# A change to a kernel

A Trainium2 kernel in Tile for eight cores. Each change is traced through the code before it is run; then its result is given, and at the end why.

## The inputs

From the reference program:

~~~python
D_MODEL = 2048
BATCH = 1
SEQ = 256
DEPTH = 2
N_EVEN = (DEPTH + 1) // 2
N_ODD = DEPTH // 2
EPS = 1e-6
DA_WIDTH = D_MODEL // 2
DA_HEADS = 8
DA_HEAD_DIM = DA_WIDTH // DA_HEADS // 2
DA_V_DIM = 2 * DA_HEAD_DIM
ROPE_DIM = DA_HEAD_DIM // 4
ROPE_THETA = 500000.0
Q_BLOCK = 128
RW_WIDTH = D_MODEL // 2
RW_HEAD = 64
RW_HEADS = RW_WIDTH // RW_HEAD
DECAY_LORA = 64
AAA_LORA = 64
GATE_LORA = 32
RW_IN = 3 * RW_WIDTH + DECAY_LORA + AAA_LORA + GATE_LORA
RW_GN_EPS = 64e-5
EVEN_IN = 3 * DA_WIDTH + RW_IN
EVEN_OUT = DA_WIDTH + RW_WIDTH
HG_EXPAND = 128
HG_HEADS = D_MODEL // HG_EXPAND
HG_HEAD_DIM = D_MODEL // HG_HEADS
HG_CHUNK = 64
ODD_IN = 4 * D_MODEL
FFN_HIDDEN = -(-8 * D_MODEL // (3 * 256)) * 256
kernel_name = "hybrid_diffattn_rwkv7_hgrn2_swiglu"
_drawn_inputs = setup_float32
def setup_float32(seed: int = 0) -> dict:
    key = jax.random.key(0)
    ks = iter(list(jax.random.split(key, 32)))
    nrm = lambda shape, scale: jax.random.normal(next(ks), shape, jnp.float32) * scale
    gain = lambda shape: 1.0 + nrm(shape, 0.02)
    D = D_MODEL
    return {
        "x": nrm((BATCH, SEQ, D), 1.0),
        "attn_norm_g": gain((DEPTH, D)),
        "ffn_norm_g": gain((DEPTH, D)),
        "final_norm_g": gain((D,)),
        "even_w_in": nrm((N_EVEN, D, EVEN_IN), D ** -0.5),
        "even_w_out": nrm((N_EVEN, EVEN_OUT, D), EVEN_OUT ** -0.5),
        "da_lambda": nrm((N_EVEN, 4, DA_HEAD_DIM), 0.1),
        "da_subln_g": gain((N_EVEN, DA_V_DIM)),
        "rw_mu": jax.random.uniform(next(ks), (N_EVEN, RW_IN), jnp.float32),
        "rw_w0": jax.random.uniform(next(ks), (N_EVEN, RW_WIDTH), jnp.float32, minval=-6.5, maxval=-1.5),
        "rw_w_up": nrm((N_EVEN, DECAY_LORA, RW_WIDTH), 0.1 * DECAY_LORA ** -0.5),
        "rw_a0": nrm((N_EVEN, RW_WIDTH), 0.1),
        "rw_a_up": nrm((N_EVEN, AAA_LORA, RW_WIDTH), 0.5 * AAA_LORA ** -0.5),
        "rw_g_up": nrm((N_EVEN, GATE_LORA, RW_WIDTH), GATE_LORA ** -0.5),
        "rw_k_k": 0.85 + nrm((N_EVEN, RW_WIDTH), 0.02),
        "rw_k_a": gain((N_EVEN, RW_WIDTH)),
        "rw_r_k": nrm((N_EVEN, RW_HEADS, RW_HEAD), 0.1),
        "rw_ln_w": gain((N_EVEN, RW_WIDTH)),
        "rw_ln_b": nrm((N_EVEN, RW_WIDTH), 0.01),
        "odd_w_in": nrm((N_ODD, D, ODD_IN), D ** -0.5),
        "odd_w_out": nrm((N_ODD, D, D), D ** -0.5),
        "hg_lower_bound": nrm((DEPTH, D), 1.0),
        "hg_norm_g": gain((N_ODD, HG_HEAD_DIM)),
        "ffn_w_gate": nrm((DEPTH, D, FFN_HIDDEN), D ** -0.5),
        "ffn_w_up": nrm((DEPTH, D, FFN_HIDDEN), D ** -0.5),
        "ffn_w_down": nrm((DEPTH, FFN_HIDDEN, D), FFN_HIDDEN ** -0.5),
    }
def setup_float32(seed=0):
    import zlib
    import numpy as np
    out = dict(_drawn_inputs(seed))
    spreads = {}
    factors = {'ffn_norm_g': 2.744,
     'final_norm_g': 2.94,
     'da_subln_g': 3.776,
     'rw_w_up': 8.0,
     'rw_a0': 2.874,
     'rw_k_k': 7.378,
     'rw_k_a': 5.749,
     'rw_ln_w': 6.233,
     'rw_ln_b': 8.0,
     'hg_norm_g': 7.559}
    for name, (base, spread) in spreads.items():
        noise = np.random.default_rng([zlib.crc32(name.encode()), seed]).standard_normal(out[name].shape)
        drawn = base * np.exp(spread * noise) if base else spread * noise
        out[name] = __import__('jax').numpy.asarray(drawn.astype(out[name].dtype))
    for name, factor in factors.items():
        out[name] = (out[name] * factor).astype(out[name].dtype)
    return out
def setup_inputs():
    return {k: jnp.asarray(v).astype(jnp.bfloat16) for k, v in setup_float32(0).items()}
~~~

## The kernel

This version passes the check below. Parts that the changes do not touch are left out, as marked.

~~~python
import math
import numpy as np
import concourse.bass as bass
from concourse import mybir
BF = mybir.dt.bfloat16
F32 = mybir.dt.float32
U8 = mybir.dt.uint8
AF = mybir.ActivationFunctionType
A = mybir.AluOpType
AX = mybir.AxisListType
C8 = ("core_a", "core_b", "hbm")
G8 = [list(range(8))]
D = 2048
S = 256
HID = 704
EPS = 1e-6
GN_EPS = 64e-5
LAM_INIT = 0.8 - 0.6 * math.exp(-0.3 * 0)
DECAY_C = 0.5 * math.exp(-0.5)
def input_shard_spec():
    return {
        "even_w_out": (None, None, C8),
# ... lines 23 to 69 left out
def kernel(tc, ins, outs):
    nc = tc.nc
    out = outs[0]
    V, SC, PE, GP = nc.vector, nc.scalar, nc.tensor, nc.gpsimd
    pid = nc.partition_id()
    from contextlib import ExitStack
    with ExitStack() as st:
# ... lines 77 to 79 left out
        tmp = st.enter_context(tc.sbuf_pool(name="tmp", bufs=2))
        ET = mybir.EngineType
# ... lines 82 to 89 left out
        def T(pool, shape, dt, tag=None, bufs=None):
            uid[0] += 1
            kw = {}
            if tag is not None:
                kw["tag"] = tag
            if bufs is not None:
                kw["bufs"] = bufs
            return pool.tile(shape, dt, name=f"{tag or 't'}_{uid[0]}", **kw)
        def MMP(dt=F32):
            return T(pools[0], [128, 512 if dt == F32 else 1024], dt, "mm")
        def SMP(dt=F32):
            return T(pools[1], [128, 512 if dt == F32 else 1024], dt, "sm")
# ... lines 102 to 160 left out
        def wload(o, i, lim=None, after=None):
            ins_ = nc.sync.dma_start(out=o, in_=i)
            ins_ = ins_.ins
            if lim is not None:
                tc.add_manual_dep(
# ... lines 166 to 168 left out
            if after is not None:
                tc.add_manual_dep(
# ... lines 171 to 174 left out
        def load_even(t, off, n, dyn=True):
            src = win[:, bass.ds(pid * 128 + off, n)] if dyn else win[:, off : off + n]
            wload(t, src.rearrange("(k p) n -> p k n", p=128))
            return t
        xgs = [T(act, [128, 8, 258], BF, f"xg{h}") for h in range(2)]
        xsl = xgs[0][:, 0:2, 0:256]
        def row(i):
            nm = ("rw_w0", "rw_a0", "rw_k_k", "rw_k_a", "rw_r_k", "rw_ln_w", "rw_ln_b")[i]
            src = ins[nm][:, :] if nm != "rw_r_k" else ins[nm][:, :, :].rearrange("a b c -> a (b c)")
            nc.sync.dma_start(out=prB[5 + i : 6 + i, :], in_=src)
# ... lines 185 to 195 left out
        w_qa = load_even(wA[:, 3], 0, 128)
        nc.sync.dma_start(out=cr[:], in_=cr_d[:, :])
        w_ka = load_even(wB[:, 0], 1024, 128)
        w_v = load_even(wA[:, 2], 5120, 128)
        nc.sync.dma_start(out=wup[0:32, 2, :], in_=ins["rw_g_up"][0])
        nc.sync.dma_start(out=prC[0:1, :], in_=ins["da_subln_g"][:, :])
        nc.sync.dma_start(out=prC[3:7, :], in_=ins["ffn_norm_g"][:, :].rearrange("l (m p) -> (l m) p", p=128))
        nc.sync.dma_start(
            out=prC[1:3, :], in_=ins["attn_norm_g"][1, bass.ds(pid * 256, 256)].rearrange("(m p) -> m p", p=128)
        )
        nc.sync.dma_start(out=prC[7:11, :], in_=ins["hg_lower_bound"][:, :].rearrange("l (m p) -> (l m) p", p=128))
        nc.sync.dma_start(out=prC[11:12, :], in_=ins["hg_norm_g"][:, :])
        nc.sync.dma_start(out=lamb[0:1, :], in_=ins["da_lambda"][:, :, :].rearrange("a b c -> a (b c)"))
        w_va = load_even(wB[:, 1], 2048, 128)
        nc.sync.dma_start(out=xsl, in_=x_in[:, bass.ds(pid * 256, 256)].rearrange("(h p) c -> p h c", p=128))
        nc.sync.dma_start(out=gfin[:], in_=ins["final_norm_g"][:].partition_broadcast(128))
        def load_sq(name, ap, lim):
            t = T(wp, [128, 16, 256], BF, name)
            for q in range(4):
                wload(t[:, 4 * q : 4 * q + 4, :], ap[q * 512 : (q + 1) * 512, :].rearrange("(k p) n -> p k n", p=128), lim)
            return t
        def load_gu(layer, lim, hold=()):
            ts = [T(wp, [128, 4, 2, HID], BF, f"wgu{g}") for g in range(4)]
            for q, nm in enumerate(("ffn_w_gate", "ffn_w_up")):
                for g in range(8):
                    if (q, g) in hold:
                        continue
                    wload(
                        ts[g // 2][:, 2 * (g % 2) : 2 * (g % 2) + 2, q, :],
                        ins[nm][layer, g * 256 : (g + 1) * 256, :].rearrange("(k p) n -> p k n", p=128),
                        lim,
                    )
            return ts
        wds = [T(wp, [128, 6, 1024], BF, f"wd{g}") for g in range(2)]
        def load_down(layer, lim, after=None):
            src = ins["ffn_w_down"][layer]
            for g in range(2):
                for q in range(2):
                    cs = slice(g * 1024 + q * 512, g * 1024 + q * 512 + 512)
                    ts_ = slice(q * 512, q * 512 + 512)
                    wload(wds[g][:, 0:3, ts_], src[0:384, cs].rearrange("(k p) n -> p k n", p=128), lim, after)
                    after = None
                    wload(wds[g][:, 3:5, ts_], src[384:640, cs].rearrange("(k p) n -> p k n", p=128), lim)
                    wload(wds[g][0:64, 5, ts_], src[640:704, cs], lim)
            return wds
        w_o0 = load_sq("w_o", ins["even_w_out"][0], 3)
        w_gu0 = load_gu(0, 3, tuple((1, g) for g in range(3, 8)))
        def rsqrt(o, ss, n, scale, eps, floor=None):
            t = T(tmp, [128, 8], F32, "rsq", 4)
            if floor is None:
                V.tensor_scalar(t[:, 0:n], ss, scale, eps, op0=A.mult, op1=A.add)
            else:
                V.tensor_scalar(t[:, 0:n], ss, floor, None, op0=A.max)
            GP.tensor_tensor(o, t[:, 0:n], mh[:, 0:n], op=A.pow)
        def gather(dst, src, stream):
            with tc.collective(replica_groups=G8, shared_outs=[dst[:]], sems=1, stream=stream) as cc:
                (r,) = cc.sems
                i = cc.remote_dma_broadcast_einops(dst[:], src[:], remote_sem=r, repeat="R p f -> S p R f")
                cc.wait_inc(r, i, acquire=[dst[:]])
        def alltoall(dst, src, stream):
            with tc.collective(replica_groups=G8, shared_outs=[dst], sems=1, stream=stream) as cc:
                (r,) = cc.sems
                i = cc.remote_dma_broadcast_einops(dst, src, remote_sem=r, rearrange="R p S f -> S p R f")
                cc.wait_inc(r, i, acquire=[dst])
# ... lines 260 to 270 left out
        for h in range(2):
            for e in range(2):
                V.memset(scs[h][e][:], 0.0)
        hTs = [T(act, [128, 6, 128], BF, f"hid{h}") for h in range(2)]
        for h in range(2):
            V.memset(hTs[h][64:128, 5, :], 0.0)
        for g in range(2):
            V.memset(wds[g][64:128, 5, :], 0.0)
        sqp = [T(psq, [128, 4, 128], F32, f"sq{h}") for h in range(2)]
        ttp = [T(psq, [128, 4, 128], F32, f"tt{h}") for h in range(2)]
        def warm(n, first=False):
            for i in range(n):
                PE.matmul(
                    fl(ttp[0])[:, 256:512], lhsT=zer[:, 0:128], rhs=zer[:], start=(first and i == 0), stop=True,
                    skip_group_check=True,
                )
        def warm2(n):
            ps = MMP()
            for i in range(n):
                PE.matmul(ps[:, 0:256], lhsT=zer[:, 0:128], rhs=zer[:], start=True, stop=True)
# ... lines 291 to 294 left out
        warm(2)
        hT0 = T(act, [128, 16, 256], BF, "hT0")
        mixg = [T(act, [128, 8, 256], BF, f"mixg{h}") for h in range(2)]
        mixes = [T(act, [128, 256], BF, f"mix{h}") for h in range(2)]
        pls = [T(act, [128, 258], BF, f"pl{h}") for h in range(2)]
        def evac0(h, g, pt, on_act):
            ts = slice(h * 128, h * 128 + 128)
            if on_act:
                for k in range(4):
                    kk_ = g * 4 + k
                    SC.activation(hT0[:, kk_, ts], pt[:, k * 128 : (k + 1) * 128], AF.Copy, scale=g0[:, kk_ : kk_ + 1])
            else:
                V.tensor_tensor(
                    hT0[:, g * 4 : g * 4 + 4, ts],
# ... lines 309 to 313 left out
        for h in range(2):
            ss = T(tmp, [128, 2], F32, "mx")
            jk = mixg[h][:].rearrange("p r f -> p (r f)")
            t = T(tmp, [128, 8], F32, "rsq", 4)
            rs = T(tmp, [128, 1], F32, "rs", 4)
            dg = T(tmp, [128, 128], BF, "dgb")
            SC.activation(jk[:, 0:1024], xt[h][:, 0:1024], AF.Square, accum_out=ss[:, 0:1])
            V.tensor_tensor_reduce(
                jk[:, 1024:2048], xt[h][:, 1024:2048], xt[h][:, 1024:2048], 1.0, 0.0, A.mult, A.add, ss[:, 1:2]
            )
            V.tensor_tensor(t[:, 1:2], ss[:, 0:1], ss[:, 1:2], op=A.add)
            V.tensor_scalar(t[:, 0:1], t[:, 1:2], 1.0 / D, EPS, op0=A.mult, op1=A.add)
            GP.tensor_tensor(rs[:], t[:, 0:1], mh[:, 0:1], op=A.pow)
            dgs.append((dg, rs))
            if h == 0:
                V.tensor_scalar(dg[:], identb, rs[:], None, op0=A.mult)
                V.tensor_copy(g0[:], psp[:, 0:16])
        for h in range(2):
            dg = dgs[h][0]
            for g in range(4):
                if h == 0 and g == 2:
                    V.tensor_scalar(dgs[1][0][:], identb, dgs[1][1][:], None, op0=A.mult)
                pt = MMP() if g % 2 else SMP()
                for k in range(4):
                    kk_ = g * 4 + k
# ... lines 339 to 344 left out
        def proj_some(ps, wt, c0, n, ks):
            for k in ks:
                PE.matmul(ps[0:n, 0:256], lhsT=wt[:, k, c0 : c0 + n], rhs=hT0[:, k, :], start=(k == 0), stop=(k == 15))
        def proj(wt, c0, n):
            ps = MMP()
            proj_some(ps, wt, c0, n, range(16))
            return ps
        def shifted(ps, i, n, name, dt=F32):
            o = T(l0, [128, 256], dt, name)
            SC.activation(o[0:n, :], ps[0:n, 0:256], AF.Copy, scale=pd[0:n, i : i + 1])
            V.scalar_tensor_tensor(
                o[0:n, 1:256], ps[0:n, 0:255], MU(i)[0:n], o[0:n, 1:256], op0=A.mult, op1=A.add
            )
            return o
        ps_k = proj(w_k, 0, 128)
        psp = SMP(BF)
# ... lines 361 to 363 left out
        MU = lambda i: pr[:, i : i + 1]
# ... lines 365 to 373 left out
        ksq = T(l0, [128, 256], BF, "ksq")
        SC.activation(ksq[:], kk0[:], AF.Square)
        rk = T(tmp, [128, 4], F32, "rk")
        ps_lo = MMP()
        proj_some(ps_lo, w_lo, 0, 128, range(16))
# ... lines 379 to 401 left out
        tw = T(l0, [128, 256], F32, "tw")
        SC.activation(tw[:], psz[:, 0:256], AF.Tanh, scale=0.5, bias=pd[:, 5:6])
        ta = T(l0, [128, 256], F32, "ta")
        SC.activation(ta[:], psz[:, 256:512], AF.Tanh, scale=0.5, bias=pd[:, 6:7])
        for h in range(2):
            V.tensor_tensor_scan(vs[:, h, 1:129], tw[:, h * 128 : h * 128 + 128], onesf[:], 0.0, op0=A.add, op1=A.add)
        ew = T(l0, [128, 2, 129], F32, "ew")
        SC.activation(ew[:], vs[:], AF.Exp, scale=-DECAY_C)
        iw = T(l0, [128, 2, 128], F32, "iw")
        SC.activation(iw[:], vs[:, :, 1:129], AF.Exp, scale=DECAY_C)
        bn = T(l0, [128, 256], F32, "bn")
        V.tensor_scalar(bn[:], ta[:], -0.5, -0.5, op0=A.mult, op1=A.add)
# ... lines 414 to 433 left out
        def tri_init(h):
            for e in range(2):
                PE.matmul(sqp[h][:, e, :], lhsT=ar[:, h, 0, :], rhs=bp[:, h, e, :], start=True, stop=True)
                PE.matmul(sqp[h][:, 2 + e, :], lhsT=bp[:, h, e, :], rhs=ar[:, h, 0, :], start=True, stop=True)
            V.copy_predicated(fl(ams[h]), maskA, fl(sqp[h]))
            cur[h] = ams[h]
        def tri_start(h):
            tb = T(l0, [128, 2, 128], BF, f"ttb{h}", 2)
            V.tensor_tensor(tb[:], ams[h][:, 2:4, :], identb.unsqueeze(1).broadcast_to([128, 2, 128]), op=A.add)
            tts[h] = tb
            for e in range(2):
                PE.matmul(
                    ttp[h][:, e, :], lhsT=identb, rhs=ams[h][:, 2 + e, :], start=(e == 0), stop=False, skip_group_check=True
                )
                PE.matmul(ttp[h][:, e, :], lhsT=identb, rhs=identb, start=False, stop=True, skip_group_check=True)
        def tri_square(h, last):
            for e in range(2):
                PE.matmul(sqp[h][:, e, :], lhsT=cur[h][:, 2 + e, :], rhs=cur[h][:, e, :], start=True, stop=True)
                if not last:
                    PE.matmul(sqp[h][:, 2 + e, :], lhsT=cur[h][:, e, :], rhs=cur[h][:, 2 + e, :], start=True, stop=True)
            n = 2 if last else 4
            sq = T(l0, [128, 4, 128], BF, f"sqs{h}", 2)
            (SC.copy if h == 0 else V.tensor_copy)(sq[:, 0:n, :], sqp[h][:, 0:n, :])
            cur[h] = sq
        def tri_update(h):
            for e in range(2):
                PE.matmul(
                    ttp[h][:, e, :], lhsT=cur[h][:, e, :], rhs=tts[h][:, e, :], start=False, stop=True, skip_group_check=True
                )
            tb = T(l0, [128, 2, 128], BF, f"ttb{h}", 2)
            (V.tensor_copy if h == 0 else SC.copy)(tb[:], ttp[h][:, 0:2, :])
            tts[h] = tb
        def score(h, e):
            ps = MMP()
            PE.matmul(ps[:, 0:128], lhsT=bp[:, h, e, :], rhs=ar[:, h, 1, :], start=True, stop=True)
            PE.matmul(
                ps[:, 128:384], lhsT=kp[:, h, e, :], rhs=ar[:, h].rearrange("p a t -> p (a t)"), start=True, stop=True
            )
            V.copy_predicated(fl(scs[h][e]), maskS, ps[:, 0:384])
# ... lines 473 to 476 left out
        def rw_x(h, step):
            if step == 0:
                px = T(psq, [128, 512], F32, "sq0")
                for e in range(2):
                    o = px[:, e * 64 : e * 64 + 64]
                    if h:
                        PE.matmul(o, lhsT=ar[:, h, 0, :], rhs=s0bd[:, e, :], start=True, stop=False)
                    PE.matmul(o, lhsT=scs[h][e][:, 1, :], rhs=vt[:, h, e * 64 : e * 64 + 64], start=(h == 0), stop=True)
                rh = T(l0, [128, 128], BF, f"rh{h}")
                SC.copy(rh[:], px[:, 0:128])
                xbs[h] = rh
            else:
                px = T(psq, [128, 512], F32, "tt1")
                for e in range(2):
# ... lines 491 to 497 left out
        def rw_state():
            pS = T(psq, [128, 512], F32, "sq0")
            for e in range(2):
                PE.matmul(pS[:, e * 64 : e * 64 + 64], lhsT=bk[:, e, :], rhs=xbs[0][:, e, :], start=True, stop=False)
                PE.matmul(
                    pS[:, e * 64 : e * 64 + 64], lhsT=bk[:, 2 + e, :], rhs=vt[:, 0, e * 64 : e * 64 + 64],
                    start=False, stop=True,
                )
            V.tensor_scalar(fl(s0bd), pS[:, 0:128], ew[:, 0, 128:129], None, op0=A.mult)
        ybs = [None, None]
        def rw_y(h):
            py = T(psq, [128, 512], F32, ("tt0", "sq1")[h])
            for e in range(2):
                o = py[:, e * 64 : e * 64 + 64]
                if h:
                    PE.matmul(o, lhsT=ar[:, h, 1, :], rhs=s0bd[:, e, :], start=True, stop=False)
                PE.matmul(o, lhsT=scs[h][e][:, 2, :], rhs=vt[:, h, e * 64 : e * 64 + 64], start=(h == 0), stop=False)
                PE.matmul(o, lhsT=scs[h][e][:, 0, :], rhs=xbs[h][:, e, :], start=False, stop=True)
            bs = T(tmp, [128, 2, 6], F32, "bs")
            mv = T(tmp, [128, 2, 2], F32, "mv")
            for e in range(2):
                V.bn_stats(bs[:, e, :], py[:, e * 64 : e * 64 + 64])
                V.bn_aggr(mv[:, e, :], bs[:, e, :])
            rs = T(tmp, [128, 2], F32, "rs2")
            rsqrt(rs[:], mv[:, :, 1], 2, 1.0, GN_EPS)
            ybs[h] = (py, mv, rs)
        def rw_yb(h):
            py, mv, rs = ybs[h]
            yb = T(l0, [128, 128], BF, "yb", 2)
            for e in range(2):
                V.tensor_scalar(
                    yb[:, e * 64 : e * 64 + 64], py[:, e * 64 : e * 64 + 64], mv[:, e, 0:1], rs[:, e : e + 1],
                    op0=A.subtract, op1=A.mult,
                )
            ybs[h] = yb
        def rw_fin(h):
            pt = SMP(BF)
            PE.transpose(pt[:, 0:128], ybs[h][:], identb)
            yt = T(l0, [128, 128], F32, "yt")
            V.scalar_tensor_tensor(yt[:], pt[:, 0:128], pr[:, 10:11], bo[:, h * 128 : h * 128 + 128], op0=A.mult, op1=A.add)
            return V.tensor_tensor(mixes[h][:, 128:256], yt[:], gt[:, h * 128 : h * 128 + 128], op=A.mult)
        def rope_a(ps):
            qb = T(l0, [128, 256], BF, "qb")
            SC.copy(qb[:], ps[:, 0:256])
            tt = T(l0, [128, 2, 256], F32, "pe")
            V.tensor_tensor(tt[:, 1, :], ps[:, 0:256], cosm, op=A.mult)
            return qb, tt
        def rope_b(qt, name, eng=GP):
            qb, tt = qt
            pp = SMP()
            PE.matmul(pp[:, 0:256], lhsT=rotT, rhs=qb[:], start=True, stop=True)
            V.tensor_tensor(tt[:, 0, :], pp[:, 0:256], sinm, op=A.mult)
            o = T(l0, [128, 256], BF, name)
            eng.tensor_tensor(o[:], tt[:, 0, :], tt[:, 1, :], op=A.add)
            return o
        va = T(l0, [128, 2, 128], BF, "va")
        wts = [None, None]
        sms, pes = [None, None], [None, None]
        def att_scores(h, parts=(0, 1)):
            kend = (h + 1) * 128
            if 0 in parts:
                ps = SMP()
                p3 = ps[:].rearrange("p (c k) -> p c k", c=2)
                for c in range(2):
                    PE.matmul(p3[:, c, 0:kend], lhsT=qr[:, h * 128 : h * 128 + 128], rhs=kc[:, c, 0:kend], start=True, stop=False)
                    PE.matmul(p3[:, c, kend - 128 : kend], lhsT=identb, rhs=maddb, start=False, stop=True)
                mx = T(tmp, [128, 2], F32, "mx")
                V.reduce_max(mx[:], p3[:, :, 0:kend], axis=AX.X)
                V.tensor_scalar(mx[:], mx[:], -0.125, None, op0=A.mult)
                sms[h] = (p3, mx)
            if 1 in parts:
                p3, mx = sms[h]
                sm = T(tmp, [128, 2], F32, "smx")
                pe = T(act, [128, 2, 256], F32, f"xt{h}")
                for c in range(2):
                    SC.activation(
                        pe[:, c, 0:kend], p3[:, c, 0:kend], AF.Exp, scale=0.125, bias=mx[:, c : c + 1], accum_out=sm[:, c : c + 1]
                    )
                sms[h], pes[h] = sm, pe
        ees = [None, None]
        def att_norm(h):
            kend = (h + 1) * 128
            sm, pe = sms[h], pes[h]
            rt = T(tmp, [128, 2], F32, "rt")
            V.reciprocal(sm[:, 1:2], sm[:, 1:2])
            V.scalar_tensor_tensor(rt[:, 0:1], sm[:, 0:1], nlam[:], sm[:, 1:2], op0=A.mult, op1=A.mult)
            V.scalar_tensor_tensor(rt[:, 1:2], sm[:, 0:1], EPS, sm[:, 0:1], op0=A.mult, op1=A.mult)
            wb = T(l0, [128, 256], BF, "wb", 2)
            V.scalar_tensor_tensor(wb[:, 0:kend], pe[:, 1, 0:kend], rt[:, 0:1], pe[:, 0, 0:kend], op0=A.mult, op1=A.add)
            wts[h] = wb
            ees[h] = rt
        def att_trans(h):
            kend = (h + 1) * 128
            pt = SMP(BF)
            for b in range(h + 1):
                PE.transpose(pt[:, b * 128 : b * 128 + 128], wts[h][:, b * 128 : b * 128 + 128], identb)
            wt = T(l0, [128, 256], BF, "wt", 2)
            SC.copy(wt[:, 0:kend], pt[:, 0:kend])
            wts[h] = wt
        obs = [None, None]
        def att_out(h):
            po = MMP() if h else SMP()
            for b in range(h + 1):
                PE.matmul(
                    po[:, 0:128], lhsT=wts[h][:, b * 128 : b * 128 + 128], rhs=va[:, b, :], start=(b == 0), stop=(b == h)
                )
            ss = T(tmp, [128, 1], F32, "ss", 4)
            SC.activation(junk[:, 0:128], po[:, 0:128], AF.Square, accum_out=ss[:])
            rs = T(tmp, [128, 1], F32, "rs", 4)
            t = T(tmp, [128, 8], F32, "rsq", 4)
            V.tensor_scalar(t[:, 0:1], ss[:], 1.0 / 128, ees[h][:, 1:2], op0=A.mult, op1=A.add)
            GP.tensor_tensor(rs[:], t[:, 0:1], mh[:, 0:1], op=A.pow)
            obs[h] = (po, rs)
        def att_ob(h):
            po, rs = obs[h]
            ob = T(l0, [128, 128], BF, "ob", 2)
            SC.activation(ob[:], po[:, 0:128], AF.Copy, scale=rs[:])
            obs[h] = ob
        def att_fin(h):
            pt = SMP(BF)
            PE.transpose(pt[:, 0:128], obs[h][:], identb)
            SC.activation(mixes[h][:, 0:128], pt[:, 0:128], AF.Copy, scale=pe2[:, 0:1])
        def lev_a(last=False, first=False):
            for h in range(2):
                tri_square(h, last)
                if first:
                    tri_start(h)
        def lev_b():
            for h in range(2):
                tri_update(h)
# ... lines 628 to 631 left out
        glx = shifted(ps_gl, 4, 32, "rkb")
        SC.activation(glx[0:32, :], glx[0:32, :], AF.Tanh, scale=0.5)
        GP.tensor_scalar(glt[0:32, :], glx[0:32, :], 0.5, 0.5, op0=A.mult, op1=A.add)
        proj_some(ps_q, w_qa, 0, 128, range(8, 16))
# ... lines 636 to 654 left out
        V.tensor_scalar(pe2[:, 0:1], pc[:, 0:1], 1.0 - LAM_INIT, None, op0=A.mult)
        lp = T(tmp, [128, 128], F32, "lp", 1)
        l4 = lamb[:].rearrange("p (a b c) -> p a b c", a=2, b=2)
        V.tensor_tensor(lp[:].rearrange("p (a c) -> p a c", a=2), l4[:, :, 0, :], l4[:, :, 1, :], op=A.mult)
        ld2 = T(tmp, [128, 2], F32, "ld2", 1)
        V.reduce_sum(ld2[:], lp[:].rearrange("p (a c) -> p a c", a=2), axis=AX.X)
        pt = SMP(BF)
        for e in range(2):
# ... lines 663 to 673 left out
        PE.matmul(psl[:, 0:2], lhsT=onesf[:], rhs=ld2[:], start=True, stop=True)
        le = T(tmp, [128, 2], F32, "le", 1)
        SC.activation(le[:], psl[:, 0:2], AF.Exp)
        nlam = T(cst, [128, 1], F32, "nlam")
# ... lines 678 to 682 left out
        proj_some(ps_v, w_v, 0, 128, range(4, 10))
        V.tensor_tensor(nlam[:], le[:, 1:2], le[:, 0:1], op=A.subtract)
        V.tensor_scalar(nlam[:], nlam[:], -LAM_INIT, None, op0=A.add)
        att_scores(0)
        lev_b()
        lev_a(last=True)
        proj_some(ps_v, w_v, 0, 128, range(10, 12))
        att_scores(1, (0,))
# ... lines 691 to 696 left out
        def proj_va(h, ks):
            for k in ks:
                PE.matmul(
                    pva[:, h * 128 : h * 128 + 128], lhsT=hT0[:, k, h * 128 : h * 128 + 128], rhs=w_va[:, k, :],
                    start=(k == 0), stop=(k == 15),
                )
# ... lines 703 to 732 left out
        rw_y(1)
        att_ob(0)
        att_out(1)
        SC.activation(bo[:], bo[:], AF.Identity, bias=pr[:, 11:12])
        att_fin(0)
        warm2(5)
        rw_yb(0)
        rw_fin(0)
        gather(mixg[0], mixes[0], "s0")
        att_ob(1)
        rw_yb(1)
        att_fin(1)
        warm2(2)
        rw_fin(1)
        gather(mixg[1], mixes[1], "s1")
        warm2(10)
        xres = T(act, [128, 2, 2, 128], F32, "xres")
        for h in range(2):
            psp = SMP(BF)
            for m in range(2):
                PE.transpose(psp[:, m * 128 : m * 128 + 128], xsl[:, h, m * 128 : m * 128 + 128], identb)
            V.tensor_copy(xres[:, h].rearrange("p m t -> p (m t)"), psp[:, 0:256])
        lbt = T(cst, [128, 2], F32, "lbt")
        V.tensor_tensor(lbt[:], pc[:, 9:11], pc[:, 7:9], op=A.subtract)
        SC.activation(lbt[:], lbt[:], AF.Tanh, scale=0.5)
        V.tensor_scalar(lbt[:], lbt[:], 0.5, 0.5, op0=A.mult, op1=A.add)
        V.tensor_scalar(pe2[:, 1:3], lbt[:], -0.5, 0.5, op0=A.mult, op1=A.add)
        V.tensor_scalar(pe2[:, 3:5], lbt[:], 0.5, 0.5, op0=A.mult, op1=A.add)
        V.tensor_scalar(pe2[:, 5:7], lbt[:], 0.5, -0.5, op0=A.mult, op1=A.add)
        p0x.close()
        pools[0] = st.enter_context(tc.psum_pool(name="pm1", bufs=5, reuse_waits="tile"))
        pools[1] = st.enter_context(tc.psum_pool(name="ps1", bufs=3, reuse_waits="tile"))
        pas = [T(act, [128, 8, 256], BF, f"xt{h}") for h in range(2)]
        pb_ = T(act, [128, 2, 8, 256], BF, "hT0")
        pbs = [pb_[:, h] for h in range(2)]
        def out_proj(h, wo, order, ps=None, ms=(0, 1)):
            if ps is None:
                ps = MMP()
            for m in ms:
                for i, (kt, r, j) in enumerate(order):
                    PE.matmul(
                        ps[:, m * 128 : m * 128 + 128], lhsT=wo[:, kt, m * 128 : m * 128 + 128],
                        rhs=mixg[h][:, r, j * 128 : j * 128 + 128], start=(i == 0), stop=(i == 15),
                    )
            return ps
        def hilo(pl, ss):
            V.tensor_copy(pl[:, 256:257], ss)
            return V.tensor_tensor(pl[:, 257:258], ss, pl[:, 256:257], op=A.subtract)
        sgs = [T(act, [128, 8, 2], BF, f"sg{h}") for h in range(2)]
        apart = [False, False]
        gates = [None, None]
        def gather_ap(dst, src, stream):
            with tc.collective(replica_groups=G8, shared_outs=[dst], sems=1, stream=stream) as cc:
                (r,) = cc.sems
                i = cc.remote_dma_broadcast_einops(dst, src, remote_sem=r, repeat="R p f -> S p R f")
                cc.wait_inc(r, i, acquire=[dst])
        def bound_a(h, ps, gcol, split=False):
            xr = xres[:, h].rearrange("p m t -> p (m t)")
            V.tensor_tensor(xr, xr, ps[:, 0:256], op=A.add)
            sq = T(tmp, [128, 256], BF, "sqx")
            SC.activation(sq[:], xr, AF.Square)
            pl = pls[h]
            for m in range(2):
                last = V.tensor_scalar(
                    pl[:, m * 128 : m * 128 + 128], xres[:, h, m, :], pc[:, gcol + m : gcol + m + 1], None, op0=A.mult
                )
            gates[h] = last
            apart[h] = split
            if split:
                gather_ap(xgs[h][:, :, 0:256], pl[:, 0:256], f"s{h}")
            return sq
        def bound_b(h, sq):
            pq = SMP()
            for m in range(2):
                PE.matmul(pq[:, 0:1], lhsT=sq[:, m * 128 : m * 128 + 128], rhs=onesb[:], start=(m == 0), stop=(m == 1))
            last = hilo(pls[h], pq[:, 0:1])
            if apart[h]:
                gather_ap(sgs[h][:], pls[h][:, 256:258], f"t{h}")
            else:
                gather(xgs[h], pls[h], f"s{h}")
            return last
        def boundary(h, ps, gcol, split=False):
            return bound_b(h, bound_a(h, ps, gcol, split))
        def token_ss(h):
            ss = T(tmp, [128, 1], F32, "ssg")
            V.reduce_sum(ss[:], sgs[h][:] if apart[h] else xgs[h][:, :, 256:258], axis=AX.XY)
            return ss
        def ffn_up(h, wgu, parts):
            xg = xgs[h]
            if 0 in parts:
                state[h] = [None, T(tmp, [128, HID], BF, "hb"), None]
            if state[h][0] is None and (1 in parts or 2 in parts):
                ss = token_ss(h)
                t = T(tmp, [128, 2], F32, "rsf")
                V.tensor_scalar(t[:, 0:1], ss[:], 4.0 / D, 4.0 * EPS, op0=A.mult, op1=A.add)
                V.tensor_scalar(t[:, 1:2], ss[:], 2.0 / D, 2.0 * EPS, op0=A.mult, op1=A.add)
                rr = T(tmp, [128, 2], F32, f"rr{h}")
                GP.tensor_tensor(rr[:], t[:], mh[:, 3:5], op=A.pow)
                state[h][0] = rr
            rr, hb, pg = state[h]
            def mm(o, q, c0, n):
                for k in range(16):
                    w = wgu[k // 4][:, k % 4, :, c0 : c0 + n] if q is None else wgu[k // 4][:, k % 4, q, c0 : c0 + n]
                    PE.matmul(
                        o, lhsT=xg[:, k // 2, (k % 2) * 128 : (k % 2) * 128 + 128], rhs=w, start=(k == 0), stop=(k == 15)
                    )
            def glu(g, u, c0, n):
                th = T(tmp, [128, 512], F32, "th")
                SC.activation(th[:, 0:n], g, AF.Tanh, scale=rr[:, 0:1])
                V.scalar_tensor_tensor(th[:, 0:n], th[:, 0:n], 1.0, g, op0=A.add, op1=A.mult)
                V.scalar_tensor_tensor(hb[:, c0 : c0 + n], u, rr[:, 1:2], th[:, 0:n], op0=A.mult, op1=A.mult)
            if 0 in parts:
                pg = MMP()
                mm(pg[:], 0, 0, 512)
                state[h][2] = pg
            if 1 in parts:
                pu = MMP()
                mm(pu[:], 1, 0, 512)
                glu(pg[:], pu[:], 0, 512)
            if 2 in parts:
                pr_ = MMP()
                mm(pr_[:, 0:384].rearrange("p (q n) -> p q n", q=2), None, 512, 192)
                glu(pr_[:, 0:192], pr_[:, 192:384], 512, 192)
        state = [None, None]
        def ffn_hid_a(h):
            hb = state[h][1]
            hT = hTs[h]
            pt = SMP(BF)
            for k in range(4):
                PE.transpose(pt[:, k * 128 : k * 128 + 128], hb[:, k * 128 : k * 128 + 128], identb)
            SC.copy(hT[:, 0:2, :], pt[:, 0:256].rearrange("p (k t) -> p k t", k=2))
            V.tensor_copy(hT[:, 2:4, :], pt[:, 256:512].rearrange("p (k t) -> p k t", k=2))
        def ffn_hid_b(h):
            hb = state[h][1]
            hT = hTs[h]
            pt = SMP(BF)
            PE.transpose(pt[:, 0:128], hb[:, 512:640], identb)
            PE.transpose(pt[0:64, 128:256], hb[:, 640:704], identb)
            SC.copy(hT[:, 4, :], pt[:, 0:128])
            V.tensor_copy(hT[0:64, 5, :], pt[0:64, 128:256])
        def ffn_hid(h):
            ffn_hid_a(h)
            ffn_hid_b(h)
        def ffn_down(h, wd, mid=None, hid=True):
# ... lines 877 to 880 left out
            for q in range(4):
# ... lines 882 to 888 left out
                if q % 2 == 0:
                    V.tensor_copy(dst, ps[:])
                else:
                    SC.copy(dst, ps[:])
                if q == 0 and mid is not None:
                    mid()
            alltoall(pbs[h], pa[:], f"s{h}")
        def ffn_sum(h):
            ps = MMP()
            for m in range(2):
                for r in range(8):
                    PE.matmul(
                        ps[:, m * 128 : m * 128 + 128], lhsT=pbs[h][:, r, m * 128 : m * 128 + 128], rhs=identb,
                        start=(r == 0), stop=(r == 7),
                    )
            return ps
        ord0 = [(j * 8 + r, r, j) for r in range(8) for j in range(2)]
        ord1 = [(2 * r + j, r, j) for r in range(8) for j in range(2)]
# ... lines 907 to 918 left out
        def load_odd(t, s_, after=None):
            for q in range(4):
                wload(
                    t[:, 4 * q : 4 * q + 4, :],
                    win1[q * 512 : (q + 1) * 512, bass.ds(pid * 256 + s_ * 2048, 256)].rearrange(
                        "(k p) n -> p k n", p=128
                    ),
                    5 if s_ in (0, 1) else 4,
                    after if q == 0 else None,
                )
        w1f = T(wp, [128, 16, 256], BF, "wC")
# ... lines 930 to 946 left out
        ffn_hid_b(1)
        ffn_down(1, w_d0, lambda: bound_b(0, sq0), False)
        l0x.close()
        l1 = st.enter_context(tc.sbuf_pool(name="l1", bufs=2, reuse_waits="tile"))
# ... lines 951 to 955 left out
        def hg_pj(h, w, ms=(0, 1), ps=None):
            if ps is None:
                ps = MMP()
            for m in ms:
                for k in range(16):
                    PE.matmul(
                        ps[:, m * 128 : m * 128 + 128], lhsT=w[:, k, m * 128 : m * 128 + 128],
                        rhs=xgs[h][:, k // 2, (k % 2) * 128 : (k % 2) * 128 + 128], start=(k == 0), stop=(k == 15),
                    )
            return ps
        def hg_stat(h):
            ss = token_ss(h)
            t = T(tmp, [128, 2], F32, "rsf")
            V.tensor_scalar(t[:, 0:1], ss[:], 1.0 / D, EPS, op0=A.mult, op1=A.add)
            V.tensor_scalar(t[:, 1:2], ss[:], 4.0 / D, 4.0 * EPS, op0=A.mult, op1=A.add)
            rr = T(l1, [128, 2], F32, "hrr")
            GP.tensor_tensor(rr[:], t[:], mh[:, 0:2], op=A.pow)
            dg = T(tmp, [128, 128], F32, "dg")
            V.tensor_scalar(dg[:], identf, rr[:, 0:1], None, op0=A.mult)
            hs[h].update(rr=rr, dg=dg)
        def hg_R(h):
            s = hs[h]
            ps = SMP()
            PE.matmul(ps[:, 0:128], lhsT=onesf[:], rhs=s["dg"][:], start=True, stop=True)
            R = T(l1, [128, 128], F32, "hR")
            SC.copy(R[:], ps[:, 0:128])
            s["R"] = R
        p2 = lambda ps: ps[:, 0:256].rearrange("p (m t) -> p m t", m=2)
        def hg_f(h):
# ... lines 985 to 987 left out
            V.tensor_tensor(th[:], p2(s["pf"]), Rb, op=A.mult)
            SC.activation(th[:], th[:], AF.Tanh, scale=0.5)
            lf = T(l1, [128, 2, 128], F32, "hlf")
            k = T(l1, [128, 2, 128], F32, "hk")
# ... lines 992 to 998 left out
        def hg_qev(h):
            s = hs[h]
            Rb = s["R"][:].unsqueeze(1).broadcast_to([128, 2, 128])
            q = T(l1, [128, 2, 128], F32, "hq")
            V.tensor_tensor(q[:], p2(s["pq"]), Rb, op=A.mult)
            s["q"] = q
        def hg_scan(h):
# ... lines 1006 to 1012 left out
            eq = T(l1, [128, 2, 128], F32, "heq")
            V.tensor_tensor(eq[:].rearrange("p e (j t) -> p e j t", j=4), b4, mid.broadcast_to([128, 2, 4, 32]), op=A.subtract)
            ek = T(l1, [128, 2, 128], BF, "hek")
            SC.activation(ek[:], eq[:], AF.Exp, scale=-1.0)
            ff = T(l1, [128, 2, 5, 4], F32, "hff")
            for e in range(2):
                me = b4[:, e, :, 15]
                V.tensor_tensor(
                    ff[:, e, 0:4, :], me.unsqueeze(2).broadcast_to([128, 4, 4]), me.unsqueeze(1).broadcast_to([128, 4, 4]),
                    op=A.subtract,
                )
                V.tensor_tensor(ff[:, e, 4, :], b[:, e, 127:128].broadcast_to([128, 4]), me, op=A.subtract)
            V.tensor_scalar(ff[:], ff[:], 0.0, None, op0=A.min)
            SC.activation(ff[:], ff[:], AF.Exp)
            SC.activation(eq[:], eq[:], AF.Exp)
            s.update(b=b, eq=eq, ek=ek, ff=ff)
        def hg_exp(h):
# ... lines 1030 to 1048 left out
            if h:
# ... lines 1050 to 1053 left out
                s["qi"] = qi
            else:
                kb = T(l1, [128, 2, 128], BF, "hkb", 1)
                GP.tensor_tensor(
# ... lines 1058 to 1061 left out
        def hg_ig(h, ks):
            s = hs[h]
            xg = xgs[h]
            if 0 in ks:
                s["pig"] = MMP()
            ps = s["pig"]
            for kt in ks:
                PE.matmul(
                    ps[:], lhsT=xg[:, kt // 2, (kt % 2) * 128 : (kt % 2) * 128 + 128], rhs=w1ig[:, kt, :],
                    start=(kt == 0), stop=(kt == 15),
                )
        def hg_one(h, q, ks):
            s = hs[h]
            if 0 in ks:
                s[f"p{q}"] = MMP()[:, 0:256]
            ps = s[f"p{q}"]
            for kt in ks:
                PE.matmul(
                    ps, lhsT=xgs[h][:, kt // 2, (kt % 2) * 128 : (kt % 2) * 128 + 128],
                    rhs=w1ig[:, kt, q * 256 : q * 256 + 256], start=(kt == 0), stop=(kt == 15),
                )
        def hg_iev(h):
            s = hs[h]
            it = T(l1, [128, 256], BF, "hi")
            SC.activation(it[:], s["p0"], AF.Copy, scale=s["rr"][:, 0:1])
            s["it"] = it
        def hg_gev(h):
            s = hs[h]
            gg = T(l1, [128, 256], F32, "hgg")
            SC.activation(gg[:], s["p1"], AF.Tanh, scale=s["rr"][:, 1:2])
            V.scalar_tensor_tensor(gg[:], gg[:], 1.0, s["p1"], op0=A.add, op1=A.mult)
            s["gg"] = gg
        def hg_igev(h):
            s = hs[h]
            s["p0"], s["p1"] = s["pig"][:, 0:256], s["pig"][:, 256:512]
            hg_iev(h)
            hg_gev(h)
# ... lines 1099 to 1111 left out
        def hg_out_a(h):
# ... lines 1113 to 1115 left out
            for e in range(2):
                o = po[:, e * 128 : e * 128 + 128]
                if h:
                    PE.matmul(o, lhsT=s["qi"][:, e, :], rhs=S1[:, e, :], start=True, stop=False)
                PE.matmul(o, lhsT=aTs[h][:, e, :], rhs=it[:, e * 128 : e * 128 + 128], start=(h == 0), stop=True)
            ss = T(l1, [128, 2], F32, "hss")
            for e in range(2):
                SC.activation(junk[:, 0:128], po[:, e * 128 : e * 128 + 128], AF.Square, accum_out=ss[:, e : e + 1])
            r2 = T(l1, [128, 2], F32, "hr2")
            rsqrt(r2[:], ss[:], 2, 1.0 / 128, EPS)
            s.update(po=po, r2=r2)
        def hg_out_b(h):
            s = hs[h]
            po, r2 = s["po"], s["r2"]
            V.tensor_scalar(r2[:], r2[:], s["rr"][:, 1:2], None, op0=A.mult)
            ob = T(l1, [128, 256], BF, "hob")
            for e in range(2):
                es = slice(e * 128, e * 128 + 128)
                V.scalar_tensor_tensor(ob[:, es], po[:, es], r2[:, e : e + 1], s["gg"][:, es], op0=A.mult, op1=A.mult)
            s["ob"] = ob
        def hg_state_a():
            s = hs[0]
            pt = SMP(BF)
            for e in range(2):
                PE.transpose(pt[:, e * 128 : e * 128 + 128], s["kb"][:, e, :], identb)
            kt_ = T(l1, [128, 256], BF, "hkt", 1)
            SC.copy(kt_[:], pt[:, 0:256])
            s["kt"] = kt_
        def hg_state_b():
            s = hs[0]
            pS = SMP()
            for e in range(2):
                PE.matmul(
                    pS[:, e * 128 : e * 128 + 128], lhsT=s["kt"][:, e * 128 : e * 128 + 128],
                    rhs=s["it"][:, e * 128 : e * 128 + 128], start=True, stop=True,
                )
            V.tensor_copy(S1[:].rearrange("p a b -> p (a b)"), pS[:, 0:256])
        def hg_fin(h):
            pt = SMP(BF)
            ob = hs[h]["ob"]
            for e in range(2):
                PE.transpose(pt[:, e * 128 : e * 128 + 128], ob[:, e * 128 : e * 128 + 128], identb)
            if h == 0:
                V.tensor_scalar(mixes[h][:], pt[:, 0:256], pc[:, 11:12], None, op0=A.mult)
            else:
                SC.activation(mixes[h][:], pt[:, 0:256], AF.Copy, scale=pc[:, 11:12])
        hg_stat(0)
        hs[0]["pf"] = hg_pj(0, w1f)
        hg_R(0)
        hg_f(0)
        hs[0]["pq"] = hg_pj(0, w1q)
        hg_qev(0)
        sq1 = bound_a(1, ffn_sum(1), 1, True)
        hg_scan(0)
        hg_ig(0, range(6))
        bound_b(1, sq1)
        hg_exp(0)
        hg_ig(0, range(6, 16))
        hg_stat(1)
        hg_igev(0)
        pf1 = hg_pj(1, w1f, (0,))
        hg_att(0)
        hg_state_a()
        hg_pj(1, w1f, (1,), pf1)
        hg_R(1)
        hs[1]["pf"] = pf1
        hg_out_a(0)
        hg_state_b()
        hg_f(1)
        pq1 = hg_pj(1, w1q)
        hs[1]["pq"] = pq1
        hg_qev(1)
        hg_out_b(0)
        hg_scan(1)
        hg_one(1, 0, range(8))
        hg_fin(0)
        gather(mixg[0], mixes[0], "s0")
        hg_one(1, 0, range(8, 16))
        hg_iev(1)
        hg_exp(1)
        hg_one(1, 1, range(11))
        hg_att(1, (0,))
        hg_one(1, 1, range(11, 13))
        hg_att(1, (1,))
        hg_one(1, 1, range(13, 16))
        hg_out_a(1)
        hg_gev(1)
        po0 = out_proj(0, w_o1, ord1)
        sq0 = bound_a(0, po0, 5, True)
        hg_out_b(1)
        hg_fin(1)
        gather(mixg[1], mixes[1], "s1")
        bound_b(0, sq0)
        warm2(5)
        def final_part(h, m, split):
            n = 128 if split else 256
            c0 = m * 128
            ps = MMP()
            for mm_ in ((m,) if split else (0, 1)):
                PE.matmul(
                    ps[:, mm_ * 128 - c0 : mm_ * 128 - c0 + 128], lhsT=xres[:, h, mm_, :], rhs=identf, start=(mm_ == m),
                    stop=False, skip_group_check=True,
                )
            for r in range(8):
                src = pbm[:, m, r, :] if split else pbs[h][:, r, :]
                PE.matmul(ps[:, 0:n], lhsT=identb, rhs=src, start=False, stop=(r == 7), skip_group_check=True)
            pl = pls[h]
            ss = T(tmp, [128, 1], F32, "ssf")
            sq = T(tmp, [128, 256], BF, "sqx")
            SC.activation(sq[:, 0:n], ps[:, 0:n], AF.Square, accum_out=ss[:])
            V.tensor_tensor(pl[:, c0 : c0 + n], ps[:, 0:n], gfin[:, c0 : c0 + n], op=A.mult)
            return ss
        def final_sum(h):
            ss = final_part(h, 0, False)
            hilo(pls[h], ss[:])
            apart[h] = False
            gather(xgs[h], pls[h], f"s{h}")
        pam = pas[1][:].rearrange("p r c -> p (r c)").rearrange("p (m r c) -> p m r c", m=2, r=8)
        pbm = pbs[1].rearrange("p r c -> p (r c)").rearrange("p (m r c) -> p m r c", m=2, r=8)
        def final_out(h):
            ss = token_ss(h)
            rs = T(tmp, [128, 1], F32, "rso")
            rsqrt(rs[:], ss[:], 1, 1.0 / D, EPS)
            xg = xgs[h]
            oh = out[0, h * 128 : h * 128 + 128, :].rearrange("p (r c) -> p r c", r=8)
            V.tensor_scalar(xg[:, 0:4, 0:256], xg[:, 0:4, 0:256], rs[:], None, op0=A.mult)
            nc.sync.dma_start(out=oh[:, 0:4], in_=xg[:, 0:4, 0:256])
            SC.activation(xg[:, 4:6, 0:256], xg[:, 4:6, 0:256], AF.Copy, scale=rs[:])
            V.tensor_scalar(xg[:, 6:8, 0:256], xg[:, 6:8, 0:256], rs[:], None, op0=A.mult)
            SC.dma_start(out=oh[:, 4:8], in_=xg[:, 4:8, 0:256])
        ffn_up(0, w_gu1, (0,))
        sq1 = bound_a(1, out_proj(1, w_o1, ord1), 5, True)
        ffn_up(0, w_gu1, (1,))
        w_d1 = load_down(1, 2, bound_b(1, sq1))
        ffn_up(1, w_gu1, (0,))
        ffn_up(0, w_gu1, (2,))
        ffn_up(1, w_gu1, (1,))
        ffn_hid(0)
        ffn_up(1, w_gu1, (2,))
        ffn_down(0, w_d1, lambda: ffn_hid(1), False)
        for m in range(2):
            for g in range(2):
                ps = MMP()
                for k in range(6):
                    PE.matmul(
                        ps[:], lhsT=hTs[1][:, k, :], rhs=w_d1[g][:, k, :].rearrange("p (r m c) -> p m r c", m=2, c=128)[:, m],
                        start=(k == 0), stop=(k == 5),
                    )
                dst = pam[:, m, 4 * g : 4 * g + 4, :].rearrange("p r c -> p (r c)")
                if g == 0:
                    V.tensor_copy(dst, ps[:])
                else:
                    SC.copy(dst, ps[:])
            alltoall(pbm[:, m], pam[:, m], ("s1", "t1")[m])
            if m == 0:
                final_sum(0)
        ss0 = final_part(1, 0, True)
        gather_ap(xgs[1][:, :, 0:128], pls[1][:, 0:128], "s1")
        ss1 = final_part(1, 1, True)
        V.tensor_tensor(ss1[:], ss1[:], ss0[:], op=A.add)
        hilo(pls[1], ss1[:])
        apart[1] = False
        gather_ap(xgs[1][:, :, 128:258], pls[1][:, 128:258], "t1")
        final_out(0)
        final_out(1)
~~~

## The check

Each version is built for the chip and then run in the instruction-level simulator with its race detector on. The run must end, and the outputs must be finite and agree with the reference within bounds. A version can fail by a data race, a semaphore race, a deadlock, NaN or inf, wrong values, a read of memory that it has not written, or a refusal by the build. The simulator fills memory that was never written with NaN and refuses most reads of bytes that still belong to an earlier tile. Tile gives a tile its slot at its first write; tiles of one tag take their slots in the order in which the code first writes them, while other ready work may be reordered; a deadlock over slots is found when the kernel is built.

## Change 1, to the kernel above

~~~diff
--- before.py
+++ after.py
@@ -775,10 +775,10 @@
                         rhs=mixg[h][:, r, j * 128 : j * 128 + 128], start=(i == 0), stop=(i == 15),
                     )
             return ps
-        def hilo(pl, ss):
-            V.tensor_copy(pl[:, 256:257], ss)
-            return V.tensor_tensor(pl[:, 257:258], ss, pl[:, 256:257], op=A.subtract)
-        sgs = [T(act, [128, 8, 2], BF, f"sg{h}") for h in range(2)]
+        sgo = [T(act, [128, 1], F32, f"sgo{h}") for h in range(2)]
+        def ssum(h):
+            return sgo[h][:]
+        sgs = [T(act, [128, 8, 1], F32, f"sg{h}") for h in range(2)]
         apart = [False, False]
         gates = [None, None]
         def gather_ap(dst, src, stream):
@@ -805,17 +805,14 @@
             pq = SMP()
             for m in range(2):
                 PE.matmul(pq[:, 0:1], lhsT=sq[:, m * 128 : m * 128 + 128], rhs=onesb[:], start=(m == 0), stop=(m == 1))
-            last = hilo(pls[h], pq[:, 0:1])
-            if apart[h]:
-                gather_ap(sgs[h][:], pls[h][:, 256:258], f"t{h}")
-            else:
-                gather(xgs[h], pls[h], f"s{h}")
+            last = V.tensor_copy(ssum(h), pq[:, 0:1])
+            gather_ap(sgs[h][:], ssum(h), f"t{h}")
             return last
         def boundary(h, ps, gcol, split=False):
             return bound_b(h, bound_a(h, ps, gcol, split))
         def token_ss(h):
             ss = T(tmp, [128, 1], F32, "ssg")
-            V.reduce_sum(ss[:], sgs[h][:] if apart[h] else xgs[h][:, :, 256:258], axis=AX.XY)
+            V.reduce_sum(ss[:], sgs[h][:], axis=AX.XY)
             return ss
         def ffn_up(h, wgu, parts):
             xg = xgs[h]
@@ -1207,7 +1204,7 @@
         gather(mixg[1], mixes[1], "s1")
         bound_b(0, sq0)
         warm2(5)
-        def final_part(h, m, split):
+        def final_part(h, m, split, ss):
             n = 128 if split else 256
             c0 = m * 128
             ps = MMP()
@@ -1220,16 +1217,13 @@
                 src = pbm[:, m, r, :] if split else pbs[h][:, r, :]
                 PE.matmul(ps[:, 0:n], lhsT=identb, rhs=src, start=False, stop=(r == 7), skip_group_check=True)
             pl = pls[h]
-            ss = T(tmp, [128, 1], F32, "ssf")
             sq = T(tmp, [128, 256], BF, "sqx")
-            SC.activation(sq[:, 0:n], ps[:, 0:n], AF.Square, accum_out=ss[:])
+            SC.activation(sq[:, 0:n], ps[:, 0:n], AF.Square, accum_out=ss)
             V.tensor_tensor(pl[:, c0 : c0 + n], ps[:, 0:n], gfin[:, c0 : c0 + n], op=A.mult)
-            return ss
         def final_sum(h):
-            ss = final_part(h, 0, False)
-            hilo(pls[h], ss[:])
-            apart[h] = False
-            gather(xgs[h], pls[h], f"s{h}")
+            final_part(h, 0, False, ssum(h))
+            gather_ap(xgs[h][:, :, 0:256], pls[h][:, 0:256], f"s{h}")
+            gather_ap(sgs[h][:], ssum(h), f"t{h}")
         pam = pas[1][:].rearrange("p r c -> p (r c)").rearrange("p (m r c) -> p m r c", m=2, r=8)
         pbm = pbs[1].rearrange("p r c -> p (r c)").rearrange("p (m r c) -> p m r c", m=2, r=8)
         def final_out(h):
@@ -1238,11 +1232,11 @@
             rsqrt(rs[:], ss[:], 1, 1.0 / D, EPS)
             xg = xgs[h]
             oh = out[0, h * 128 : h * 128 + 128, :].rearrange("p (r c) -> p r c", r=8)
-            V.tensor_scalar(xg[:, 0:4, 0:256], xg[:, 0:4, 0:256], rs[:], None, op0=A.mult)
-            nc.sync.dma_start(out=oh[:, 0:4], in_=xg[:, 0:4, 0:256])
-            SC.activation(xg[:, 4:6, 0:256], xg[:, 4:6, 0:256], AF.Copy, scale=rs[:])
-            V.tensor_scalar(xg[:, 6:8, 0:256], xg[:, 6:8, 0:256], rs[:], None, op0=A.mult)
-            SC.dma_start(out=oh[:, 4:8], in_=xg[:, 4:8, 0:256])
+            V.tensor_scalar(xg[:, 0:2, 0:256], xg[:, 0:2, 0:256], rs[:], None, op0=A.mult)
+            nc.sync.dma_start(out=oh[:, 0:2], in_=xg[:, 0:2, 0:256])
+            SC.activation(xg[:, 2:4, 0:256], xg[:, 2:4, 0:256], AF.Copy, scale=rs[:])
+            V.tensor_scalar(xg[:, 4:8, 0:256], xg[:, 4:8, 0:256], rs[:], None, op0=A.mult)
+            SC.dma_start(out=oh[:, 2:8], in_=xg[:, 2:8, 0:256])
         ffn_up(0, w_gu1, (0,))
         sq1 = bound_a(1, out_proj(1, w_o1, ord1), 5, True)
         ffn_up(0, w_gu1, (1,))
@@ -1269,12 +1263,12 @@
             alltoall(pbm[:, m], pam[:, m], ("s1", "t1")[m])
             if m == 0:
                 final_sum(0)
-        ss0 = final_part(1, 0, True)
+        ss2 = T(tmp, [128, 2], F32, "mx")
+        final_part(1, 0, True, ss2[:, 0:1])
         gather_ap(xgs[1][:, :, 0:128], pls[1][:, 0:128], "s1")
-        ss1 = final_part(1, 1, True)
-        V.tensor_tensor(ss1[:], ss1[:], ss0[:], op=A.add)
-        hilo(pls[1], ss1[:])
-        apart[1] = False
-        gather_ap(xgs[1][:, :, 128:258], pls[1][:, 128:258], "t1")
+        final_part(1, 1, True, ss2[:, 1:2])
+        gather_ap(xgs[1][:, :, 128:256], pls[1][:, 128:256], "s0")
+        V.tensor_tensor(ssum(1), ss2[:, 0:1], ss2[:, 1:2], op=A.add)
+        gather_ap(sgs[1][:], ssum(1), "t1")
         final_out(0)
         final_out(1)
~~~

### Trace

1. The diff, hunk by hunk.
 - Hunk 1: `hilo` goes. `sgo` (two [128, 1] F32 tiles in `act`) and `ssum` arrive. `sgs` goes from [128, 8, 2] BF to [128, 8, 1] F32.
 - Hunk 2: `bound_b` copies `pq[:, 0:1]` to `sgo[h]` and always gathers it into `sgs[h]` on `t{h}`. `token_ss` always reads `sgs[h]`.
 - Hunks 3 and 4: `final_part` takes `ss` as its accumulator. Tag `ssf` goes. `final_sum` gathers columns 0:256 on `s{h}` and the sum on `t{h}`.
 - Hunk 5: `final_out` splits the eight blocks 2 / 2 / 4 instead of 4 / 2 / 2, with stores 0:2 and 2:8.
 - Hunk 6: `ss2` ([128, 2] F32, `tmp`, tag `mx`). The half 128:256 of token half 1 moves to `s0`, and its sum goes alone on `t1`.

2. New tiles and bytes. `sgs` was 8·2·2 = 32 bytes per partition and is now 8·1·4 = 32. `sgo` adds 4 bytes per tile before padding. The two slots of `ssf` disappear. Growth is tiny, so no sum is needed.

3. Is each F32 operand legal? `V.tensor_copy(ssum(h), pq[:, 0:1])` reads one PSUM input in F32 and writes SBUF F32. In the gather, `repeat="R p f -> S p R f"` has f = 1: source [128, 1], destination [128, 8, 1], 4 bytes per partition and sender. The old pair of bf16 values was also 4 bytes. Source and destination share a dtype, so no DMA cast arises. `V.reduce_sum(ss[:], sgs[h][:], axis=AX.XY)` reduces 8×1 F32 values to one F32 value: an F32 accumulation.

4. Does every `token_ss` find written `sgs`?
 - Layer 1, half 1: `bound_a(1, ffn_sum(1), 1, True)`, then `bound_b(1, sq1)` precedes `hg_stat(1)`.
 - Half 0: the `mid` lambda calls `bound_b(0, sq0)` before `hg_stat(0)`.
 - Second FFN: `bound_b(0, sq0)` and `bound_b(1, sq1)` precede the first `token_ss` of each half. For half 0, part 0 of `ffn_up` does not read the sum; part 1 reads it.
 - Final: `final_sum(0)` and the last `gather_ap(sgs[1][:], ssum(1), "t1")` precede `final_out`.
 Every printed read has its writer.

5. Who now fills `xgs[h][:, :, 0:256]`? Before, `bound_b` with `apart[h]` false sent all 258 columns. Now, at a boundary, only `if split:` in `bound_a` sends the data. Is there a call with `split` false? All three printed direct calls of `bound_a` pass `True`. `boundary` keeps `split=False` as its default, and the calls for the first FFN and the one that makes the first `sq0` lie in left-out lines. An unsplit call there would leave the matmuls of `ffn_up` on bytes that no gather wrote. No printed line shows such a call, so this stays a risk and not a finding.

6. Is column 256:258 still read anywhere printed? `token_ss` no longer reads `xgs` there. `hg_pj`, `ffn_up`, `hg_ig` and `hg_one` slice `(k % 2) * 128` to +128, which ends at 256. `final_out` takes 0:256. The unsent columns of `pls` and `xgs` have no reader. `hilo` has no printed caller left.

7. The returned `last`. `w_d1 = load_down(1, 2, bound_b(1, sq1))` passes it as `after`. It used to be the result of `V.tensor_tensor` and is now that of `V.tensor_copy`, both VectorE instructions. The part of `wload` that uses it is left out.

8. The accumulators. `final_part(0, 0, False, ssum(0))` makes `SC.activation(... accum_out=ss)` write `sgo[0]`, which still holds the sum from the last `bound_b`. Could the old value be added in? The removed code gave `accum_out` a fresh, never-initialised `ssf` tile, where an addition onto old contents would have met NaN or leftovers. So the output replaces. The earlier remote DMA that reads `sgo[0]` is a tracked reader, and Tile orders the new write behind it.

9. `ss2`, tag `mx`, two slots. Earlier tiles of the tag: two in the first norm, then two in `att_scores`. `ss2` is the fifth and takes slot 0 in first-write order. The third tile's last reader is the `Exp` activation of `att_scores(0)`, long before. Part m = 0 writes column 0, part m = 1 writes column 1, and `V.tensor_tensor(ssum(1), ss2[:, 0:1], ss2[:, 1:2])` comes after both. ScalarE to VectorE is a tracked dependency through one tile. No circular wait forms: the writers of `ss2` wait only on earlier tiles.

10. Streams at the end, in code order:
 - s1: alltoall of `pbm` 0
 - s0: `xgs[0]` 0:256
 - t0: `sgs[0]`
 - t1: alltoall of `pbm` 1
 - s1: `xgs[1]` 0:128
 - s0: `xgs[1]` 128:256
 - t1: `sgs[1]`
 Every core runs the same order, so no cross-core cycle appears. `ssum(1)` needs `pbm` 1, hence the first t1 collective, which precedes the second one on its stream.

11. Can an increment of the second s0 gather meet the first one's wait? The second does not need `xgs[0]`, so data alone does not separate them. Each collective requests its own `sems=1`, declares `shared_outs`, and names its `stream`; peers wait for a collective's ready signals. An existing pair tests whether data separated s0 uses before: `gather(mixg[0], mixes[0], "s0")` and then `bound_a(0, po0, 5, True)` on s0. One core's second send needs only its own first receipt, and the second target, `xgs[0]`, does not depend on another core having received `mixg[0]`. So the stream itself must already separate such collectives. The new pair asks for nothing beyond that, though it is the first with no local data link.

12. Regions written together. s1 writes `xgs[1]` columns 0:128 and s0 writes 128:256, disjoint in every block. Earlier readers of `xgs[1]` are the `ffn_up(1, ...)` matmuls, before `hid` and `down`. `pls[1]` is sent as 0:128 while 128:256 is written by part m = 1: again disjoint.

13. `final_out` coverage. VectorE scales 0:2 and 4:8, ScalarE 2:4: all eight blocks once. Stores `oh[:, 0:2]` and `oh[:, 2:8]` cover the output once. The second store waits on both engines through Tile. `rs` depends on `sgs[h]` and the scaled data on `xgs[h]`. For half 1 the latter means both the s1 and s0 receipts, which `acquire=[dst]` marks.

14. Numbers. The sum was a bf16 high part plus a bf16 remainder; now it is F32 throughout, so accuracy rises. Half 1 adds two partial F32 sums, as before. The scalings 1/D and 4/D are untouched.

15. Weighing. No printed line yields a fault. The riskiest new access is the second s0 gather into `xgs[1][:, :, 128:256]`, closed by the per-stream collective with its own `shared_outs` and `acquire=[dst]`. Behind it stands the question of an unsplit `boundary` call in left-out lines, which would fail as a read of unwritten or stale data. The forecast is a pass.

Verdict before the run: it passes the check (chance of passing: 76 in 100).

### Result

The version passed the check.

## Why change 1 passed

A near version produced NaN or inf:

~~~text
concourse.bass_interp.WorkerFailure: Worker process crashed during simulation: 3 (exit code 1)
Worker 3 raised bass_rust.NonfiniteError: pl0_52_274 has 2 nan elements, 0.78125%
~~~

From that version to this one (the hunks that bear on the fault; 3 others are left out):

~~~diff
--- before.py
+++ after.py
@@ -776,7 +776,8 @@
                     )
             return ps
+        sgo = [T(act, [128, 1], F32, f"sgo{h}") for h in range(2)]
         def ssum(h):
-            return pls[h][:, 256:258].bitcast(F32)
-        sgs = [T(act, [128, 8, 2], BF, f"sg{h}") for h in range(2)]
+            return sgo[h][:]
+        sgs = [T(act, [128, 8, 1], F32, f"sg{h}") for h in range(2)]
         apart = [False, False]
         gates = [None, None]
@@ -806,8 +807,5 @@
                 PE.matmul(pq[:, 0:1], lhsT=sq[:, m * 128 : m * 128 + 128], rhs=onesb[:], start=(m == 0), stop=(m == 1))
             last = V.tensor_copy(ssum(h), pq[:, 0:1])
-            if apart[h]:
-                gather_ap(sgs[h][:], pls[h][:, 256:258], f"t{h}")
-            else:
-                gather(xgs[h], pls[h], f"s{h}")
+            gather_ap(sgs[h][:], ssum(h), f"t{h}")
             return last
         def boundary(h, ps, gcol, split=False):
@@ -815,5 +813,5 @@
         def token_ss(h):
             ss = T(tmp, [128, 1], F32, "ssg")
-            V.reduce_sum(ss[:], (sgs[h][:] if apart[h] else xgs[h][:, :, 256:258]).bitcast(F32), axis=AX.XY)
+            V.reduce_sum(ss[:], sgs[h][:], axis=AX.XY)
             return ss
         def ffn_up(h, wgu, parts):
~~~

The easiest place to break was the partial sum's storage. In the near version `ssum` returned `pls[h][:, 256:258].bitcast(F32)`: four bytes of a tile that is otherwise bf16. An F32 value stored there reads, as bf16, as two numbers, and the low half is arbitrary mantissa bits that can form a bf16 NaN pattern. The near run's message names `pl0_52_274` with "2 nan elements, 0.78125%". Two of 256 is 0.78125%, which fits a two-column, 128-partition view, that is `pls[0][:, 256:258]` checked as bf16. Likely the access is `gather_ap(sgs[h][:], pls[h][:, 256:258], f"t{h}")`, which still sends those columns in bf16; the message does not name the instruction.

This version keeps the value right with `sgo = [T(act, [128, 1], F32, f"sgo{h}") for h in range(2)]`, with `sgs` now `[128, 8, 1], F32`, and with `gather_ap(sgs[h][:], ssum(h), f"t{h}")`. Writer, transfer and `V.reduce_sum(ss[:], sgs[h][:], axis=AX.XY)` all use F32, and no printed bf16 gather of `pls` goes past column 256.

The rule, that bytes are checked for finiteness in the dtype of the access, comes from the message together with the differing lines. On the chip (not run) a plain copy would move the bits unchanged.

The trace in hindsight. The forecast was right. Step 3 decided it: source, destination and reduction share F32; step 6 adds that no printed line still reads columns 256:258. The trace did not foresee the bf16-view hazard that this avoids.
Step 11's premise, "One core's second send needs only its own first receipt", holds for local data: `cc.wait_inc` holds later accesses of the `acquire=` buffer, and the second send there reads `pls[0]`, built from `out_proj(0, w_o1, ord1)`, which reads `mixg[0]`. Its conclusion, "the stream itself must already separate such collectives", does not follow from that and is a guess about unseen builder behaviour. The pass settles, for the simulator, that the two last `s0` gathers do not race.
Step 5 rested on left-out lines; the result settles that no unsplit call left data unsent. Step 7 also leaned on them.

To carry over. When F32 values are packed into a bf16 tile by `bitcast`, check that every access of those bytes, the gather's source included, uses the F32 view; a separate F32 tile carried as F32 end to end closes the question.
